# A change to a kernel

A Trainium2 kernel in raw Bass for eight cores. Each change is traced through the code before it is run; then its result is given, and at the end why.

## The inputs

From the reference program:

~~~python
D_MODEL = 1024
BATCH = 8
SEQ = 4096
DEPTH = 1
HEAD_DIM = 64
MIX_WIDTH = D_MODEL
ATTN_WIDTH = MIX_WIDTH // 2
SGU_WIDTH = MIX_WIDTH - ATTN_WIDTH
N_Q_HEADS = ATTN_WIDTH // HEAD_DIM
N_KV_HEADS = 2
Q_PER_KV = N_Q_HEADS // N_KV_HEADS
KV_WIDTH = N_KV_HEADS * HEAD_DIM
N_SGU_HEADS = 8
SGU_HEAD_DIM = SGU_WIDTH // N_SGU_HEADS
WINDOW = 128
BLOCK = 128
CHUNK = 128
NORM_EPS = 1e-5
NEG_INF = -1e30
SPLIT_SIZES = (ATTN_WIDTH, KV_WIDTH, KV_WIDTH, ATTN_WIDTH, SGU_WIDTH, SGU_WIDTH, SGU_WIDTH)
IN_WIDTH = sum(SPLIT_SIZES)
kernel_name = "hybrid_swa_sink_gmlp_parallel_heads"
def setup_inputs(seed: int = 0) -> dict:
    key = jax.random.key(seed)
    ks = jax.random.split(key, 12)
    f32 = jnp.float32
    x = jax.random.normal(ks[0], (BATCH, SEQ, D_MODEL), f32)
    norm_g = 1.0 + 0.02 * jax.random.normal(ks[1], (DEPTH, D_MODEL), f32)
    w_in = jax.random.normal(ks[2], (DEPTH, D_MODEL, IN_WIDTH), f32) * D_MODEL ** -0.5
    b_in = 0.02 * jax.random.normal(ks[3], (DEPTH, IN_WIDTH), f32)
    attn_sinks = 0.5 * jax.random.normal(ks[4], (DEPTH, N_Q_HEADS), f32)
    sgu_ln_g = 1.0 + 0.02 * jax.random.normal(ks[5], (DEPTH, SGU_WIDTH), f32)
    sgu_ln_b = 0.02 * jax.random.normal(ks[6], (DEPTH, SGU_WIDTH), f32)
    sgu_w = jax.random.normal(ks[7], (DEPTH, N_SGU_HEADS, CHUNK, CHUNK), f32) * CHUNK ** -0.5
    sgu_b = 1.0 + 0.02 * jax.random.normal(ks[8], (DEPTH, N_SGU_HEADS, CHUNK), f32)
    w_out = jax.random.normal(ks[9], (DEPTH, MIX_WIDTH, D_MODEL), f32) * MIX_WIDTH ** -0.5
    b_out = 0.02 * jax.random.normal(ks[10], (DEPTH, D_MODEL), f32)
    final_norm_g = 1.0 + 0.02 * jax.random.normal(ks[11], (D_MODEL,), f32)
    return {"x": x, "norm_g": norm_g, "w_in": w_in, "b_in": b_in,
            "attn_sinks": attn_sinks, "sgu_ln_g": sgu_ln_g, "sgu_ln_b": sgu_ln_b,
            "sgu_w": sgu_w, "sgu_b": sgu_b, "w_out": w_out, "b_out": b_out,
            "final_norm_g": final_norm_g}
~~~

## The kernel

This version passes the check below. Parts that the changes do not touch are left out, as marked.

~~~python
from contextlib import ExitStack
import itertools
import numpy as np
import ml_dtypes
import concourse.bass as bass
import concourse.mybir as mybir
from concourse.bass_utils import run_bass_kernel_spmd
F32 = mybir.dt.float32
BF16 = mybir.dt.bfloat16
AF = mybir.ActivationFunctionType
ALU = mybir.AluOpType
D = 1024
T = 4096
NCORES = 8
NT = T // 128
NS = T // 512
EPS = 1e-5
NCB = 22
CB_U, CB_VS, CB_ZS, CB_ZA, CB_Q, CB_K, CB_V = 0, 4, 8, 12, 16, 20, 21
PA_G, PA_BIAS, PA_ID, PA_W = 0, 8, 30, 94
PB_SINK, PB_LNB, PB_LNG, PB_BV, PB_MK, PB_MC, PB_W = 0, 4, 8, 12, 140, 332, 396
BLK_X, BLK_Y, BLK_Z = (0, 3), (1, 4), (2, 5)
S_BANK, V_BANK = 0, 4
POOL_W = ()
X1_BEHIND = (15, 16, 17, 18)
STIR = (24, 4)
LAST_PARTS = (512, 384, 128)
def build_program():
    nc = bass.Bass("TRN2", target_bir_lowering=False)
    def din(name, shape, dt=F32):
        return nc.dram_tensor(name, list(shape), dt, kind="ExternalInput").ap()
# ... lines 32 to 41 left out
    out_d = nc.dram_tensor("out", [T, D], F32, kind="ExternalOutput").ap()
    wout_v = wout_d.rearrange("(k p) c -> k p c", p=128)
    def x_rows(n):
        return x_d[n * 128:(n + 1) * 128, :]
    def out_rows(n):
        return out_d[n * 128:(n + 1) * 128, :]
    with ExitStack() as es:
        def sb(name, shape, dt):
            return es.enter_context(nc.sbuf_tensor(name, list(shape), dt))
        def sem(name):
            return es.enter_context(nc.semaphore(name))
# ... lines 53 to 66 left out
        PT = sb("PT", [128, 2, 1536], BF16)
        ET = sb("ET", [128, 2, 1536], BF16)
        LR = sb("LR", [128, 2, 512], F32)
# ... lines 70 to 75 left out
        WT = sb("WT_bf", [128, 8, 128], BF16)
# ... lines 77 to 94 left out
        pp = es.enter_context(nc.psum_tensor("pp", [128, 8, 512], F32))
# ... lines 96 to 116 left out
        d_mx = [sem(f"d_mx{i}") for i in range(4)]
        d_xt = [sem(f"d_xt{i}") for i in range(4)]
        d_wo = [sem(f"d_wo{i}") for i in range(8)]
        d_pa, d_pb, d_bvs, d_wT, d_bsB, d_bout, d_gf = (sem(n) for n in ("d_pa", "d_pb", "d_bvs", "d_wT", "d_bsB", "d_bout", "d_gf"))
        d_o = [sem(f"d_o{i}") for i in range(4)]
        d_end, d_end0, d_end1 = [sem(f"d_end{i}") for i in range(2, 6)], sem("d_end0"), sem("d_end1")
        at, used = {}, [0] * 8
        def bank(b):
            return pp[:, b, :]
        def stage(cb):
            i = cb % 8
            return xe[:, i, :] if i < 4 else mix32[:, (i - 4) * D:(i - 3) * D]
        def landed(cb):
            i = cb % 8
            return (d_xe[i] if i < 4 else d_mx[i - 4]), 16 * (cb // 8 + 1)
        def converted(cb):
            if cb in POOL_W:
                return s_wp, POOL_W.index(cb) + 1
            return s_wd, cb + 1 - sum(p < cb for p in POOL_W)
        def wide(st, tt):
            return xT[:, st % 2, :, tt * 128:(tt + 1) * 128]
        def kslot(n):
            return (n // 4 % 3) * 4 + n % 4
        def rsx_of(st, tt):
            return 4 * st + tt + 1 if st < 2 else 7 + st
        def blk(i):
            return slice(i * 256, (i + 1) * 256)
        def tensor(e):
            issued = {"scores": 0, "products": 0}
            def banks_free(banks):
                for b in banks:
                    if used[b]:
                        e.wait_ge(done[b], used[b])
            def take(name, b):
                used[b] += 1
                at[name] = (b, used[b])
                if used[b] > 1:
                    e.wait_ge(done[b], used[b] - 1)
                if b < V_BANK and issued["scores"]:
                    e.wait_ge(s_et, issued["scores"])
                if V_BANK <= b < V_BANK + 2 and issued["products"]:
                    e.wait_ge(s_ma, issued["products"])
            def stir(count):
                for _ in range(count):
                    e.matmul(bank(0), lhsT=zsT[:, 0, 0:128], rhs=zsT[:, 0, :], start=True, stop=True)
            def transposes(st, tt, b):
                take(("T", st, tt), b)
                e.wait_ge(s_xnd, 4 * st + tt + 1)
                out = bank(b).bitcast(BF16).rearrange("p (c t) -> p c t", c=8)
                for c in range(8):
                    i = e.transpose(out[:, c, :], xn[:, tt % 3, c * 128:(c + 1) * 128], ident)
                i.then_inc(full[b], 1)
            def need_w(cb):
                s, v = converted(cb)
                e.wait_ge(s, v)
            def need_xT(st, tt):
                if st < 2:
                    b, k = at["T", st, tt]
                    e.wait_ge(done[b], k)
                else:
                    e.wait_ge(d_xt[tt], 16 * (st - 1))
            def fm(name, st, cb, b):
                take((name, st), b)
                for k in range(8):
                    i = e.matmul(bank(b), lhsT=w_all[:, cb, k, :], rhs=xT[:, st % 2, k, :], start=(k == 0), stop=(k == 7))
                i.then_inc(full[b], 1)
            def by_tile(c, b, first, last):
                if first == 0:
                    take((f"u{c}", 0), b)
                    need_w(CB_U + c)
                for tt in range(first, last):
                    if c == 0:
                        need_xT(0, tt)
                    for k in range(8):
                        i = e.matmul(bank(b)[:, tt * 128:(tt + 1) * 128], lhsT=w_all[:, CB_U + c, k, :],
                                     rhs=xT[:, 0, k, tt * 128:(tt + 1) * 128], start=(k == 0), stop=(k == 7))
                if last == 4:
                    i.then_inc(full[b], 1)
            def vs_by_block():
                for tt in range(4):
                    take((f"vs{tt}", 0), 4 + tt)
                for c in range(4):
                    need_w(CB_VS + c)
                    for tt in range(4):
                        for k in range(8):
                            i = e.matmul(bank(4 + tt)[:, c * 128:(c + 1) * 128], lhsT=xT[:, 0, k, tt * 128:(tt + 1) * 128],
                                         rhs=w_all[:, CB_VS + c, k, :], start=(k == 0 and c == 0), stop=(k == 7),
                                         skip_group_check=True)
                        if c == 3:
                            i.then_inc(full[4 + tt], 1)
            def vs(st, tt, b):
                take((f"vs{tt}", st), b)
                for k in range(8):
                    i = e.matmul(bank(b), lhsT=wide(st, tt)[:, k, :], rhs=w_all[:, CB_VS:CB_VS + 4, k, :], start=(k == 0), stop=(k == 7))
                i.then_inc(full[b], 1)
            def values(st, b):
                take(("v", st), b)
                for tt in range(4):
                    for k in range(8):
                        i = e.matmul(bank(b)[:, tt * 128:(tt + 1) * 128], lhsT=wide(st, tt)[:, k, :], rhs=w_all[:, CB_V, k, :],
                                     start=(k == 0 and tt == 0), stop=(k == 7), skip_group_check=True)
                i.then_inc(full[b], 1)
            def scores(n):
                st, j = n // 4, n % 4
                if n:
                    e.wait_ge(s_et, n)
                banks_free(range(S_BANK, S_BANK + 4))
                issued["scores"] += 1
                if j == 0:
                    for name in ("q0", "q1", "q2", "q3", "k"):
                        b, k = at[name, st]
                        e.wait_ge(done[b], k)
                cur, prev = kslot(n), kslot(n - 1) if n else kslot(n)
                def quarter(i, g, slot, qh, keys, part):
                    r, q0 = slice(g * 64, (g + 1) * 64), j * 128 + qh * 64
                    return e.matmul(pp[part * 64:(part + 1) * 64, S_BANK + i // 3 * 2 + i % 3 // 2, i % 3 % 2 * 256:(i % 3 % 2 + 1) * 256],
                                    lhsT=kT[r, slot, keys * 64:(keys + 1) * 64], rhs=qT[r, st % 2, :, q0:q0 + 64],
                                    start=True, stop=True, skip_group_check=True)
                def kind_z(g):
                    quarter(BLK_Z[g], g, cur, 0, 0, 0)
                    return quarter(BLK_Z[g], g, prev, 1, 1, 1)
                def kind_x(g):
                    quarter(BLK_X[g], g, cur, 1, 0, 0)
                    return quarter(BLK_X[g], g, cur, 1, 1, 1)
                def kind_y(g):
                    quarter(BLK_Y[g], g, prev, 0, 0, 0)
                    return quarter(BLK_Y[g], g, prev, 0, 1, 1)
                kind_x(0), kind_x(1)
                kind_y(0), kind_y(1)
                kind_z(0)
                kind_z(1).then_inc(s_sc, 1)
            def products(n):
                p2, cur, prev = n % 2, kslot(n), kslot(n - 1)
                banks_free((V_BANK, V_BANK + 1))
                issued["products"] += 1
                if n == 0:
                    e.wait_ge(s_mk, 1)
                else:
                    e.wait_ge(s_fd, 2 * n)
                    e.wait_ge(s_ma, n)
                if n % 4 == 0:
                    b, k = at["v", n // 4]
                    e.wait_ge(done[b], k)
                def half(qh, what, g):
                    return pp[g * 64:(g + 1) * 64, V_BANK + qh, what * 256:(what + 1) * 256]
                def weights(what, slot, r, g):
                    return ones64[r, :] if what else v_r[r, slot, g * 64:(g + 1) * 64]
                for what in range(1 if n else 2):
                    for kh, slot in ((0, cur), (1, prev)) if n else ((0, cur),):
                        r = slice(kh * 64, (kh + 1) * 64)
                        for g in range(2):
                            e.matmul(half(kh, what, g), lhsT=weights(what, slot, r, g), rhs=PT[r, p2, blk(BLK_Z[g])], start=what == 0,
                                     stop=False, skip_group_check=True)
                for what in range(2):
                    for qh, where, slot in ((1, BLK_X, cur), (0, BLK_Y, prev)) if n else ((1, BLK_X, cur),):
                        for g in range(2):
                            i = e.matmul(half(qh, what, g), lhsT=weights(what, slot, slice(0, 128), g),
                                         rhs=(ET if what and n else PT)[:, p2, blk(where[g])],
                                         start=n == 0 and what == 0, stop=True, skip_group_check=True)
                i.then_inc(s_pv, 1)
            def mix(st, jj, b):
                take((f"mix{jj}", st), b)
                if jj == 0:
                    e.wait_ge(s_vl, 4 * st + 4)
                for pc in range(4):
                    for hh in range(2):
                        i = e.matmul(bank(b)[hh * 64:(hh + 1) * 64, pc * 128:(pc + 1) * 128], lhsT=vln[:, pc, (2 * jj + hh) * 64:(2 * jj + hh + 1) * 64],
                                     rhs=WT[:, 2 * jj + hh, :], start=(pc == 0), stop=True, skip_group_check=True)
                i.then_inc(full[b], 1)
            def cmat(b):
                take("cmat", b)
                e.wait_ge(s_WT, 1)
                for jj in range(4):
                    for hh in range(2):
                        i = e.matmul(bank(b)[hh * 64:(hh + 1) * 64, jj * 128:(jj + 1) * 128], lhsT=ones64[:, :], rhs=WT[:, 2 * jj + hh, :],
                                     start=(jj == 0), stop=True, skip_group_check=True)
                i.then_inc(full[b], 1)
            def out(n, hf, b, c0, width):
# ... lines 295 to 303 left out
                i.then_inc(full[b], 1)
            def half_out(n, hf, b):
                out(n, hf, b, 512 * hf, 512)
            e.wait_ge(s_zero, 1)
# ... lines 308 to 321 left out
            for c in range(4):
                need_w(CB_ZS + c)
                fm(f"zs{c}", 0, CB_ZS + c, c)
            for c in range(4):
                need_w(CB_ZA + c)
                fm(f"za{c}", 0, CB_ZA + c, 4 + c)
            need_w(CB_Q)
            fm("q0", 0, CB_Q, 0)
            transposes(1, 0, 6)
            need_w(CB_Q + 1)
            fm("q1", 0, CB_Q + 1, 1)
            transposes(1, 1, 7)
            need_xT(1, 0)
            vs(1, 0, 6)
            need_w(CB_Q + 2)
            fm("q2", 0, CB_Q + 2, 2)
            need_w(CB_Q + 3)
            fm("q3", 0, CB_Q + 3, 3)
            transposes(1, 2, 7)
            need_xT(1, 1)
            vs(1, 1, 6)
            need_w(CB_K)
            fm("k", 0, CB_K, 4)
            transposes(1, 3, 7)
            need_w(CB_V)
            values(0, 5)
            cmat(4)
            scores(0)
            need_xT(1, 2)
            vs(1, 2, 7)
            scores(1)
            need_xT(1, 3)
            fm("q0", 1, CB_Q, 6)
            products(0)
            fm("q1", 1, CB_Q + 1, 7)
            fm("q2", 1, CB_Q + 2, 6)
            scores(2)
            fm("q3", 1, CB_Q + 3, 7)
            products(1)
            mix(0, 0, 6)
            fm("k", 1, CB_K, 7)
            scores(3)
            mix(0, 1, 6)
            values(1, 7)
            products(2)
            mix(0, 2, 6)
            fm("u0", 1, CB_U, 0)
            fm("u1", 1, CB_U + 1, 1)
            mix(0, 3, 6)
            fm("u2", 1, CB_U + 2, 2)
            products(3)
            vs(1, 3, 3)
            fm("u3", 1, CB_U + 3, 7)
            fm("zs0", 1, CB_ZS, 6)
            fm("zs1", 1, CB_ZS + 1, 0)
            fm("zs2", 1, CB_ZS + 2, 1)
            fm("zs3", 1, CB_ZS + 3, 2)
            fm("za0", 1, CB_ZA, 3)
            fm("za1", 1, CB_ZA + 1, 4)
            fm("za2", 1, CB_ZA + 2, 5)
            fm("za3", 1, CB_ZA + 3, 7)
            scores(4)
            for st in range(1, NS - 1):
                n, o, x1 = 4 * st, 4 * (st - 1), st + 1
                for tt in range(4):
                    need_xT(x1, tt)
                fm("q0", x1, CB_Q, 6)
                if st == 1:
                    fm("q1", x1, CB_Q + 1, 7)
                scores(n + 1)
                if st == 1:
                    fm("q2", x1, CB_Q + 2, 6)
                products(n)
                mix(st, 0, 7)
                if st > 1:
                    fm("q1", x1, CB_Q + 1, 6)
                    fm("q2", x1, CB_Q + 2, 0)
                if st == 1:
                    for k in range(8):
                        e.wait_ge(d_wo[k], 16)
                if st == 1:
                    fm("q3", x1, CB_Q + 3, 0)
                half_out(o, 0, 1)
                half_out(o, 1, 6)
                scores(n + 2)
                products(n + 1)
                mix(st, 1, 7)
                if st > 1:
                    fm("q3", x1, CB_Q + 3, 6)
                fm("k", x1, CB_K, 0 if st > 1 else 6)
                half_out(o + 1, 0, 1)
                half_out(o + 1, 1, 6)
                scores(n + 3)
                products(n + 2)
                mix(st, 2, 7)
                values(x1, 6)
                half_out(o + 2, 0, 0)
                half_out(o + 2, 1, 1)
                half_out(o + 3, 0, 6)
                scores(n + 4)
                products(n + 3)
                mix(st, 3, 7)
                half_out(o + 3, 1, 6)
                fm("u0", x1, CB_U, 0)
                fm("u1", x1, CB_U + 1, 1)
                vs(x1, 0, 7)
                fm("u2", x1, CB_U + 2, 2)
                vs(x1, 1, 3)
                fm("u3", x1, CB_U + 3, 6)
                vs(x1, 2, 4)
                vs(x1, 3, 5)
                fm("zs0", x1, CB_ZS, 7)
                fm("zs1", x1, CB_ZS + 1, 0)
                fm("zs2", x1, CB_ZS + 2, 1)
                fm("zs3", x1, CB_ZS + 3, 2)
                fm("za0", x1, CB_ZA, 3)
                fm("za1", x1, CB_ZA + 1, 4)
                fm("za2", x1, CB_ZA + 2, 0)
                fm("za3", x1, CB_ZA + 3, 7)
            st, o = NS - 1, 4 * (NS - 2)
            n = 4 * st
            half_out(o, 0, 6)
            scores(n + 1)
            products(n)
            mix(st, 0, 7)
            half_out(o, 1, 6)
            half_out(o + 1, 0, 0)
            mix(st, 1, 7)
            half_out(o + 1, 1, 6)
            scores(n + 2)
            products(n + 1)
            mix(st, 2, 7)
            half_out(o + 2, 0, 6)
            half_out(o + 2, 1, 0)
            half_out(o + 3, 0, 6)
            mix(st, 3, 7)
            scores(n + 3)
            products(n + 2)
            half_out(o + 3, 1, 7)
            half_out(n, 0, 0)
            half_out(n, 1, 6)
            half_out(n + 1, 0, 7)
            products(n + 3)
            half_out(n + 1, 1, 1)
            half_out(n + 2, 0, 2)
            half_out(n + 2, 1, 3)
            out(n + 3, 0, 0, 0, 512)
            out(n + 3, 1, 7, 512, 384)
            out(n + 3, 2, 6, 896, 128)
        def scalar(e):
            warmed = itertools.count(1)
            def warm(func):
                c = next(warmed)
                e.activation(out=dmy[:, c:c + 1], in_=dmy[:, 0:1], func=func)
            squared = {"x": 0, "o": 0, "last": None}
            def into_junk(which):
                if squared["last"]:
                    e.wait_ge(s_sqx if squared["last"] == "x" else s_sqo, squared[squared["last"]])
                squared[which] += 1
                squared["last"] = which
            def square_x(st, tt):
                e.wait_ge(d_xa[tt], 16 * (st + 1))
                into_junk("x")
                e.activation(out=junk[:], in_=xa[:, tt, :], func=AF.Square, accum_out=st_ss[:, st % 2, tt:tt + 1]).then_inc(s_sqx, 1)
            def copy_T(st, tt):
                b, k = at["T", st, tt]
                e.wait_ge(full[b], k)
                e.activation(out=wide(st, tt), in_=bank(b).bitcast(BF16).rearrange("p (c t) -> p c t", c=8), func=AF.Copy).then_inc(done[b], 1)
            def fm(name, st, cb, dst, func):
                b, k = at[name, st]
                e.wait_ge(full[b], k)
                e.activation(out=dst, in_=bank(b), func=func, bias=bias_fm[:, cb:cb + 1]).then_inc(done[b], 1)
            def q(st, c):
                fm(f"q{c}", st, CB_Q + c, qT[:, st % 2, c, :], AF.Identity)
            def k(st):
                ks = (st % 3) * 4
                fm("k", st, CB_K, kT[:, ks:ks + 4, :].rearrange("p a b -> p (a b)"), AF.Identity)
            def gelu_u(st, c):
                if st:
                    e.wait_ge(s_ms, 4 * (st - 1) + c + 1)
                fm(f"u{c}", st, CB_U + c, uT[:, c, :], AF.Gelu)
            def gelu_vs(st, tt):
                b, k = at[f"vs{tt}", st]
                e.wait_ge(done[b], k)
                vb = tt
                e.activation(out=vs_f[:, vb, :], in_=vs_f[:, vb, :], func=AF.Gelu).then_inc(s_gv, 1)
            def silu_zs(st, c):
                if st:
                    e.wait_ge(s_uz, 4 * (st - 1) + c + 1)
                fm(f"zs{c}", st, CB_ZS + c, zsT[:, c, :], AF.Silu)
            def silu_za(st, c):
                if st and c == 0:
                    e.wait_ge(s_za, 4 * st)
                fm(f"za{c}", st, CB_ZA + c, zaT[:, c, :], AF.Silu)
            def exp_s(n):
                e.wait_ge(s_sc, n + 1)
                if n > 1:
                    e.wait_ge(s_pv, n - 1)
                e.activation(out=ET[:, n % 2, :].rearrange("p (g b) -> p g b", g=2),
                             in_=pp[:, S_BANK:S_BANK + 4, :].rearrange("p (g a) b -> p g (a b)", g=2)[:, :, 0:768], func=AF.Exp,
                             scale=0.125).then_inc(s_et, 1)
# ... lines 523 to 545 left out
            square_x(0, 3)
            copy_T(0, 2)
            copy_T(0, 3)
            for c in range(4):
                gelu_u(0, c)
# ... lines 551 to 560 left out
            silu_za(0, 1)
            square_x(1, 1)
            silu_za(0, 2)
            silu_za(0, 3)
            q(0, 0)
            copy_T(1, 0)
            square_x(1, 2)
            warm(AF.Exp)
            q(0, 1)
            copy_T(1, 1)
            square_x(1, 3)
            e.wait_ge(d_pb, 16)
            e.activation(out=esink[:], in_=sinks, func=AF.Exp).then_inc(s_es, 1)
            q(0, 2)
            q(0, 3)
            copy_T(1, 2)
            k(0)
            copy_T(1, 3)
            e.wait_ge(s_es, 1)
            exp_s(0)
            exp_s(1)
            q(1, 0)
            inverse(0)
            q(1, 1)
            q(1, 2)
            exp_s(2)
            q(1, 3)
            inverse(1)
            k(1)
            exp_s(3)
            square_x(2, 0)
            square_x(2, 1)
            inverse(2)
# ... lines 594 to 615 left out
            silu_za(1, 3)
            for st in range(1, NS - 1):
                n, o, x1 = 4 * st, 4 * (st - 1), st + 1
                more = st + 3 < NS
                warm(AF.Exp)
                if st == 1:
# ... lines 622 to 627 left out
                if st > 1:
                    q(x1, 1)
                    q(x1, 2)
                else:
                    q(x1, 3)
                    square_x(3, 2)
# ... lines 634 to 700 left out
        LAST = NT - 1
# ... lines 702 to 728 left out
            e.wait_ge(s_gfm, 1)
            e.wait_ge(s_root, 8)
            e.activation(out=last_x, in_=last_x, func=AF.Copy, scale=st_fr[:, 3:4]).then_inc(s_yl, 1)
            e.wait_ge(s_yl, 1)
            e.dma_start(out=out_rows(LAST)[:, 0:512], in_=last_x).then_inc(d_end0, 16)
        def vector(e):
            def convert(cb):
                s, v = landed(cb)
                e.wait_ge(s, v)
                e.tensor_tensor(out=w_all[:, cb, :, :], in0=stage(cb).rearrange("p (k c) -> p k c", k=8),
                                in1=gcol.unsqueeze(2).to_broadcast([128, 8, 128]), op=ALU.mult).then_inc(s_wd, 1)
            def scale_x(st, tt):
                e.wait_ge(s_rsx, rsx_of(st, tt))
                if st or tt == 3:
                    ot, ow = (st, 0) if tt == 3 else (st - 1, tt or 3)
                    if ot > 1:
                        e.wait_ge(d_xt[ow], 16 * (ot - 1))
                    else:
                        b, k = at["T", ot, ow]
                        e.wait_ge(full[b], k)
                e.tensor_scalar(out=xn[:, tt % 3, :], in0=xa[:, tt, :], scalar1=st_rs[:, st % 2, tt:tt + 1], scalar2=None,
                                op0=ALU.mult).then_inc(s_xnd, 1)
            def copy_T(st, tt):
                b, k = at["T", st, tt]
                e.wait_ge(full[b], k)
                e.tensor_copy(out=wide(st, tt), in_=bank(b).bitcast(BF16).rearrange("p (c t) -> p c t", c=8)).then_inc(done[b], 1)
            def q(st, c):
                b, k = at[f"q{c}", st]
                e.wait_ge(full[b], k)
                e.tensor_scalar(out=qT[:, st % 2, c, :], in0=bank(b), scalar1=bias_fm[:, CB_Q + c:CB_Q + c + 1], scalar2=None,
                                op0=ALU.add).then_inc(done[b], 1)
            def v(st):
                b, k = at["v", st]
                ks = (st % 3) * 4
                e.wait_ge(full[b], k)
                e.tensor_tensor(out=v_r[:, ks:ks + 4, :], in0=bank(b).rearrange("p (a c) -> p a c", a=4),
                                in1=bv_bc.unsqueeze(1).to_broadcast([128, 4, 128]), op=ALU.add).then_inc(done[b], 1)
            def vs_bias(st, tt):
                b, k = at[f"vs{tt}", st]
                e.wait_ge(full[b], k)
                if st:
                    e.wait_ge(s_vl, 4 * st + tt - 3)
                e.tensor_tensor(out=vs_f[:, tt, :], in0=bank(b), in1=bvs[:], op=ALU.add).then_inc(done[b], 1)
            def vs_stats(st, tt):
                t = 4 * st + tt
                e.wait_ge(s_gv, t + 1)
                e.bn_stats(out=st_bn[:, t % 4, :], in_=vs_f[:, t % 4, :]).then_inc(s_bn, 1)
            def vs_aggr(st, tt):
                t = 4 * st + tt
                e.wait_ge(s_bn, t + 1)
                e.bn_aggr(out=st_mv[:, t % 4, :], in_=st_bn[:, t % 4, :]).then_inc(s_mv, 1)
            def vs_norm(st, tt):
                t = 4 * st + tt
                if st and tt == 0:
                    b, k = at["mix3", st - 1]
                    e.wait_ge(full[b], k)
                e.wait_ge(s_lr, t + 1)
                e.tensor_scalar(out=vln[:, tt, :], in0=vs_f[:, t % 4, :], scalar1=st_mv[:, t % 4, 0:1], scalar2=st_lr[:, t % 4:t % 4 + 1],
                                op0=ALU.subtract, op1=ALU.mult).then_inc(s_vl, 1)
            def gate(st, c):
# ... lines 789 to 792 left out
                e.tensor_tensor(out=uT[:, c, :], in0=uT[:, c, :], in1=zsT[:, c, :], op=ALU.mult).then_inc(s_uz, 1)
            def mixed(st, jj):
                b, k = at[f"mix{jj}", st]
                t = 4 * st + jj
                e.wait_ge(full[b], k)
                if t > 1:
                    e.wait_ge(s_ms, t - 1)
                e.scalar_tensor_tensor(out=sgt[:, jj % 2, :].rearrange("p (c t) -> p c t", c=4), in0=bank(b).rearrange("p (c t) -> p c t", c=4),
                                       scalar=lng[:, jj:jj + 1], in1=Cmat[:, jj, :].unsqueeze(1).to_broadcast([128, 4, 128]),
                                       op0=ALU.mult, op1=ALU.add).then_inc(done[b], 1)
            def mask(n):
                e.wait_ge(s_et, n + 1)
                if n > 1:
                    e.wait_ge(s_pv, n - 1)
                to, of = (t[:, n % 2, :].rearrange("p (i c q) -> p i c q", i=6, c=4) for t in (PT, ET))
                m = mask6.rearrange("p (i q) -> p i q", i=6).unsqueeze(2).to_broadcast([128, 6, 4, 64])
                e.tensor_tensor(out=to, in0=of, in1=m, op=ALU.mult).then_inc(s_mk, 1)
            def fold(n):
                e.wait_ge(s_mk, n + 1)
                for rows, where in ((slice(64, 128), BLK_X), (slice(0, 64), BLK_Y)):
                    to, z = (t[rows, n % 2, :].rearrange("p (i q) -> p i q", i=6) for t in (ET, PT))
                    pick, rest = (slice(w[0], w[1] + 1, w[1] - w[0]) for w in (where, BLK_Z))
                    e.tensor_tensor(out=to[:, pick], in0=z[:, pick], in1=z[:, rest], op=ALU.add).then_inc(s_fd, 1)
            def gated(n):
                st, j, lb = n // 4, n % 4, n % 2
                e.wait_ge(s_za, n + 1)
                if st > 1 and j == 0:
                    b, k = at["o1", 4 * (st - 2) + 3]
                    e.wait_ge(full[b], k)
                e.tensor_tensor(out=mixT[:, st % 2, 0:4, j * 128:(j + 1) * 128].rearrange("p c (h q) -> p h c q", h=2),
                                in0=pp[:, V_BANK:V_BANK + 2, 0:256].rearrange("p h (c q) -> p h c q", c=4),
                                in1=LR[:, lb, :].rearrange("p (c h q) -> p h c q", c=4, h=2), op=ALU.mult).then_inc(s_ma, 1)
            def residual(n, hf, buf, c0, width):
                b, k = at[f"o{hf}", n]
                if hf == 0 and n < NT - 4:
                    e.wait_ge(s_bo, n + 1)
                elif hf == 0:
                    e.wait_ge(s_bl, n - NT + 5)
                e.wait_ge(full[b], k)
                e.tensor_tensor(out=buf[:, n % 4, c0:c0 + width], in0=bank(b)[:, 0:width], in1=buf[:, n % 4, c0:c0 + width],
                                op=ALU.add).then_inc(done[b], 1)
            def halves(n, hf):
                residual(n, hf, xe if n < NT - 4 else xa, 512 * hf, 512)
            def with_bias(n):
                if n < NT - 4:
                    e.wait_ge(d_xe[n % 4], 48 + 16 * (n // 4 + 1))
                    if n == 0:
                        e.wait_ge(d_bout, 16)
                    e.tensor_tensor(out=xe[:, n % 4, :], in0=xe[:, n % 4, :], in1=bout[:], op=ALU.add).then_inc(s_bo, 1)
                else:
                    e.wait_ge(s_xnd, n + 1)
                    e.tensor_tensor(out=xa[:, n % 4, :], in0=xa[:, n % 4, :], in1=bout[:], op=ALU.add).then_inc(s_bl, 1)
            def normed(n):
                if n == 0:
                    e.wait_ge(d_gf, 16)
                e.wait_ge(s_fr, n + 1)
                e.scalar_tensor_tensor(out=xe[:, n % 4, :], in0=xe[:, n % 4, :], scalar=st_fr[:, n % 4:n % 4 + 1], in1=gf[:],
                                       op0=ALU.mult, op1=ALU.mult).then_inc(s_y, 1)
            def normed_last(n, c0=0, width=D):
                s = n % 4
                e.wait_ge(s_root, 2 * s + 2)
                c = slice(c0, c0 + width)
                e.scalar_tensor_tensor(out=xa[:, s, c], in0=xa[:, s, c], scalar=st_fr[:, s:s + 1], in1=gf[:, c],
                                       op0=ALU.mult, op1=ALU.mult).then_inc(s_yd, 1)
            def gates(n):
                if n == 0:
                    for c in range(4):
                        b, k = at[f"za{c}", 0]
                        e.wait_ge(done[b], k)
                e.wait_ge(s_er, n + 1)
                e.tensor_tensor(out=LR[:, n % 2, :].rearrange("p (c q) -> p c q", c=4), in0=LR[:, n % 2, :].rearrange("p (c q) -> p c q", c=4),
                                in1=zaT[:, :, n * 128:(n + 1) * 128], op=ALU.mult).then_inc(s_za, 1)
            def WT_bf():
                e.wait_ge(d_wT, 16)
                e.wait_ge(d_pb, 16)
                e.tensor_tensor(out=WT[:], in0=stage_wT, in1=mask_c.unsqueeze(1).to_broadcast([128, 8, 128]), op=ALU.mult).then_inc(s_WT, 1)
            def Cmat_of():
                b, k = at["cmat"]
                e.wait_ge(d_bsB, 16)
                e.wait_ge(full[b], k)
                for jj in range(4):
                    i = e.scalar_tensor_tensor(out=Cmat[:, jj, :], in0=bank(b)[:, jj * 128:(jj + 1) * 128], scalar=lnb[:, jj:jj + 1],
                                               in1=Cmat[:, jj, :], op0=ALU.mult, op1=ALU.add)
                i.then_inc(done[b], 1)
            e.memset(zsT[:, 0, :], 0.0).then_inc(s_zero, 1)
            e.wait_ge(d_pa, 16)
            scale_x(0, 0)
            copy_T(0, 0)
            scale_x(0, 1)
            copy_T(0, 1)
            scale_x(0, 2)
            convert(0)
            scale_x(0, 3)
            for cb in range(1, 11):
                convert(cb)
            e.wait_ge(d_bvs, 16)
            vs_bias(0, 0)
            convert(11)
            vs_bias(0, 1)
            vs_bias(0, 2)
            convert(12)
            vs_bias(0, 3)
            convert(13)
            vs_stats(0, 0)
            vs_aggr(0, 0)
            convert(14)
            vs_stats(0, 1)
            vs_aggr(0, 1)
            convert(15)
            vs_stats(0, 2)
            vs_aggr(0, 2)
            convert(16)
            scale_x(1, 0)
            convert(17)
            vs_stats(0, 3)
            vs_aggr(0, 3)
            scale_x(1, 1)
            convert(18)
            vs_norm(0, 0)
            convert(19)
            scale_x(1, 2)
            vs_bias(1, 0)
            convert(20)
            scale_x(1, 3)
            vs_norm(0, 1)
            convert(21)
            vs_bias(1, 1)
            WT_bf()
            v(0)
            Cmat_of()
            vs_norm(0, 2)
            vs_norm(0, 3)
            mask(0)
            vs_bias(1, 2)
            mask(1)
            fold(1)
            for c in range(4):
                gate(0, c)
            gates(0)
            gated(0)
            mask(2)
            fold(2)
            mixed(0, 0)
            gates(1)
            gated(1)
            mixed(0, 1)
            mask(3)
            fold(3)
            v(1)
            mixed(0, 2)
            gates(2)
            gated(2)
            with_bias(0)
            with_bias(1)
            mixed(0, 3)
            scale_x(2, 0)
            gates(3)
            gated(3)
            vs_bias(1, 3)
            scale_x(2, 1)
            scale_x(2, 2)
# ... lines 954 to 970 left out
            with_bias(2)
            for st in range(1, NS - 1):
                n, o, x1 = 4 * st, 4 * (st - 1), st + 1
                def early(tt):
# ... lines 975 to 1001 left out
                else:
                    early(2)
                    gated(n + 1)
                    halves(o + 1, 0)
                    halves(o + 1, 1)
                    early(3)
                mask(n + 3)
                fold(n + 3)
                mixed(st, 2)
                v(x1)
                gated(n + 2)
                halves(o + 2, 0)
                halves(o + 2, 1)
                if st == 1:
                    early(0)
                halves(o + 3, 0)
                normed(o)
                mask(n + 4)
                fold(n + 4)
                mixed(st, 3)
                halves(o + 3, 1)
                if st == 1:
                    early(1)
                normed(o + 1)
                if st == 1:
                    early(2)
                gated(n + 3)
                vs_bias(x1, 0)
                if st == 1:
                    early(3)
                normed(o + 2)
                vs_stats(x1, 0)
                vs_aggr(x1, 0)
                vs_bias(x1, 1)
                normed(o + 3)
                vs_norm(x1, 0)
                vs_stats(x1, 1)
                vs_aggr(x1, 1)
                vs_bias(x1, 2)
                vs_norm(x1, 1)
                vs_stats(x1, 2)
                vs_aggr(x1, 2)
                vs_bias(x1, 3)
                vs_norm(x1, 2)
                vs_stats(x1, 3)
                vs_aggr(x1, 3)
                with_bias(n)
                vs_norm(x1, 3)
                gate(x1, 0)
                gate(x1, 1)
                with_bias(n + 1)
                gate(x1, 2)
                with_bias(n + 2)
                gate(x1, 3)
                if st + 2 < NS:
                    q(st + 2, 0)
                with_bias(n + 3)
            st, o = NS - 1, 4 * (NS - 2)
            n = 4 * st
            halves(o, 0)
            mask(n + 1)
            fold(n + 1)
            mixed(st, 0)
            halves(o, 1)
            gated(n)
            halves(o + 1, 0)
            mixed(st, 1)
            halves(o + 1, 1)
            normed(o)
            mask(n + 2)
            halves(o + 2, 0)
            mixed(st, 2)
            gated(n + 1)
            halves(o + 2, 1)
            fold(n + 2)
            halves(o + 3, 0)
            mixed(st, 3)
            mask(n + 3)
            halves(o + 3, 1)
            fold(n + 3)
            gated(n + 2)
            halves(n, 0)
            normed(o + 1)
            halves(n, 1)
            normed(o + 2)
            halves(n + 1, 0)
            halves(n + 1, 1)
            gated(n + 3)
            normed(o + 3)
            normed_last(n)
            halves(n + 2, 0)
            halves(n + 2, 1)
            normed_last(n + 1)
            residual(n + 3, 0, xa, 0, 512)
            residual(n + 3, 1, xa, 512, 384)
            par = LAST % 2
            b, k = at["o2", LAST]
            width = LAST_PARTS[2]
            e.wait_ge(full[b], k)
            e.wait_ge(s_ms, NT)
            e.tensor_tensor(out=last_y, in0=bank(b)[:, 0:width], in1=xa[:, 3, D - width:], op=ALU.add).then_inc(s_lasty, 1)
            e.tensor_tensor(out=bank(b)[:, 0:width], in0=bank(b)[:, 0:width], in1=xa[:, 3, D - width:], op=ALU.add).then_inc(s_lasty, 1)
            e.wait_ge(s_lasty, 2)
            e.scalar_tensor_tensor(out=bank(b)[:, width:2 * width], in0=bank(b)[:, 0:width], scalar=1.0 / D, in1=last_y, op0=ALU.mult,
                                   op1=ALU.mult, accum_out=st_ms[:, par, 2:3]).then_inc(s_lasty, 1)
            normed_last(n + 2, 0, 512)
# ... lines 1108 to 1118 left out
        def gpsimd(e):
# ... lines 1120 to 1126 left out
            def rstd_vs(st, tt):
                t = 4 * st + tt
                v = t % 4
                e.wait_ge(s_mv, t + 1)
                e.tensor_scalar(out=st_ve[:, v:v + 1], in0=st_mv[:, v, 1:2], scalar1=1.0, scalar2=EPS, op0=ALU.mult,
                                op1=ALU.add).then_inc(s_ve, 1)
                e.wait_ge(s_ve, t + 1)
                e.tensor_tensor(out=st_lr[:, v:v + 1], in0=st_ve[:, v:v + 1], in1=nh[:, 0:1], op=ALU.pow).then_inc(s_lr, 1)
            def rstd_o(n):
                s = n % 4
                e.wait_ge(s_sqo, n + 1)
                e.tensor_scalar(out=st_fm[:, s:s + 1], in0=st_fs[:, s:s + 1], scalar1=1.0 / D, scalar2=EPS, op0=ALU.mult,
                                op1=ALU.add).then_inc(s_fm, 1)
                e.wait_ge(s_fm, n + 1)
                e.tensor_tensor(out=st_fr[:, s:s + 1], in0=st_fm[:, s:s + 1], in1=nh[:, 0:1], op=ALU.pow).then_inc(s_fr, 1)
            def sgu(st, jj):
                b, k = at[f"mix{jj}", st]
                if st > 1 and jj == 0:
                    ob, ok = at["o1", 4 * (st - 2) + 3]
                    e.wait_ge(full[ob], ok)
                e.wait_ge(s_uz, 4 * st + jj + 1)
                e.wait_ge(done[b], k)
                e.tensor_tensor(out=mixT[:, st % 2, 4 + jj, :], in0=sgt[:, jj % 2, :], in1=uT[:, jj, :], op=ALU.mult).then_inc(s_ms, 1)
            def gates(n):
                st, j, lb = n // 4, n % 4, n % 2
                if j == 0:
                    for c in range(4):
                        b, k = at[f"za{c}", st]
                        e.wait_ge(done[b], k)
                e.wait_ge(s_er, n + 1)
                e.tensor_tensor(out=LR[:, lb, :].rearrange("p (c q) -> p c q", c=4), in0=LR[:, lb, :].rearrange("p (c q) -> p c q", c=4),
                                in1=zaT[:, :, j * 128:(j + 1) * 128], op=ALU.mult).then_inc(s_za, 1)
            def load_w_out(k):
                e.dma_start(out=w_out[:, k, :], in_=wout_v[k]).then_inc(d_wo[k], 16)
# ... lines 1161 to 1179 left out
            for k in range(8):
                load_w_out(k)
            sgu(0, 0)
            sgu(0, 1)
            rstd_x(2, 0, 4)
            sgu(0, 2)
            sgu(0, 3)
            rstd_vs(1, 0)
            rstd_vs(1, 1)
            rstd_vs(1, 2)
            rstd_vs(1, 3)
            for st in range(1, NS - 1):
                n, o, x1 = 4 * st, 4 * (st - 1), st + 1
                if st > 1 and st + 2 < NS:
                    rstd_x(st + 2, 0, 4)
                gates(n)
                sgu(st, 0)
                gates(n + 1)
                if st == 1:
                    rstd_x(st + 2, 0, 4)
                sgu(st, 1)
                rstd_o(o)
                gates(n + 2)
                sgu(st, 2)
                rstd_o(o + 1)
                gates(n + 3)
                sgu(st, 3)
                rstd_o(o + 2)
                rstd_o(o + 3)
                rstd_vs(x1, 0)
                rstd_vs(x1, 1)
                rstd_vs(x1, 2)
                rstd_vs(x1, 3)
            st, o = NS - 1, 4 * (NS - 2)
            n = 4 * st
            gates(n)
            sgu(st, 0)
            rstd_o(o)
            sgu(st, 1)
            gates(n + 1)
            sgu(st, 2)
            rstd_o(o + 1)
            sgu(st, 3)
            rstd_o(o + 2)
            gates(n + 2)
            rstd_o(o + 3)
            gates(n + 3)
            e.wait_ge(s_sqo, NT - 1)
            e.tensor_scalar(out=st_fm[:, 2:3], in0=st_ms[:, LAST % 2, 3:4], scalar1=1.0 / D, scalar2=EPS, op0=ALU.mult,
                            op1=ALU.add).then_inc(s_fm, 1)
            b, k = at["o0", LAST]
            e.wait_ge(done[b], k)
            e.wait_ge(s_ms, NT)
            e.tensor_tensor(out=last_x, in0=xa[:, 3, 0:512], in1=gf[:, 0:512], op=ALU.mult).then_inc(s_gfm, 1)
        def sync(e):
            def load_x(st, tt):
                if st:
                    e.wait_ge(s_xnd, 4 * (st - 1) + tt + 1)
                e.dma_start(out=xa[:, tt, :], in_=x_rows(4 * st + tt)).then_inc(d_xa[tt], 16)
            def load_w(cb):
                if cb >= 8:
                    s, v = converted(cb - 8)
                    e.wait_ge(s, v)
                e.dma_start(out=stage(cb), in_=win_d[cb]).then_inc(landed(cb)[0], 16)
            def load_xe(n):
                s = n % 4
                if n < 4:
                    c, v = converted(16 + s)
                    e.wait_ge(c, v)
                else:
                    e.wait_ge(d_o[s], 16 * (n // 4))
                e.dma_start(out=xe[:, s, :], in_=x_rows(n)).then_inc(d_xe[s], 16)
            def turn(st, tt):
                if tt == 0:
                    b, k = at["v" if st == 2 else "za3", st - 2]
                    e.wait_ge(full[b], k)
                e.wait_ge(s_xnd, 4 * st + tt + 1)
                e.dma_start_transpose(out=wide(st, tt), in_=xn[:, tt % 3, :]).then_inc(d_xt[tt], 16)
            def store(n):
                e.wait_ge(s_y, n + 1)
                e.dma_start(out=out_rows(n), in_=xe[:, n % 4, :]).then_inc(d_o[n % 4], 16)
            for tt in range(4):
                load_x(0, tt)
            for cb in range(NCB):
                load_w(cb)
                if cb == 2:
                    e.dma_start(out=bvs[:], in_=bvs_d).then_inc(d_bvs, 16)
                if cb in X1_BEHIND:
                    load_x(1, X1_BEHIND.index(cb))
                if cb == 19:
                    e.dma_start(out=pb[:], in_=pb_d).then_inc(d_pb, 16)
            e.dma_start(out=stage_wT, in_=wT_d).then_inc(d_wT, 16)
            e.dma_start(out=Cmat[:], in_=bsB_d).then_inc(d_bsB, 16)
            for tt in range(4):
                load_x(2, tt)
            e.wait_ge(d_wo[3], 16)
            e.dma_start(out=bout[:], in_=bout_d).then_inc(d_bout, 16)
            load_xe(0)
            load_xe(1)
            load_xe(2)
            load_xe(3)
            e.dma_start(out=gf[:], in_=gf_d).then_inc(d_gf, 16)
            for tt in range(4):
                turn(2, tt)
                load_x(3, tt)
            for st in range(1, NS - 1):
                n, o = 4 * st, 4 * (st - 1)
                if st + 2 < NS:
                    for tt in range(4):
                        turn(st + 2, tt)
                        if st + 3 < NS:
                            load_x(st + 3, tt)
                        if st == 1 and tt in (0, 2):
                            store(o + tt // 2)
                if st > 1:
# ... lines 1295 to 1301 left out
                load_xe(n + 3)
            o, n = 4 * (NS - 2), 4 * (NS - 1)
            store(o)
            store(o + 1)
# ... lines 1306 to 1317 left out
            for s in range(4):
                e.wait_ge(d_o[s], 16 * (NS - 1))
                e.wait_ge(d_end[s], 16)
            e.wait_ge(d_end0, 16)
# ... lines 1322 to 1348 left out
    def words(m):
        return np.ascontiguousarray(m.astype(ml_dtypes.bfloat16)).view(f32)
# ... lines 1351 to 1359 left out
_NC_CACHE = {}
# ... lines 1361 to 1375 left out
~~~

## The check

Each version is built for the chip and then run in the instruction-level simulator with its race detector on. The run must end, and the outputs must be finite and agree with the reference within bounds. A version can fail by a data race, a semaphore race, a deadlock, NaN or inf, wrong values, a read of memory that it has not written, or a refusal by the build. The simulator fills memory that was never written with NaN and refuses most reads of bytes that still belong to an earlier tile. The race detector takes semaphore waits and drains, with what follows from them, as order. Queue order serves between TensorE's matmuls and transposes, except in the row-tile case below; on another engine it does not order a compute instruction's write after an earlier compute instruction's read, whatever the distance. It also counts as data races, when nothing orders them, two engines on one PSUM bank and 32-partition quadrant, reads included; two matmuls from different row tiles of one tiling mode into one bank and quadrant; and two Pool instructions in which different Q7 cores both read or both write the same 16 partitions, the cores being counted from each operand's start partition. A wait on an engine's compute instruction covers its earlier compute instructions. Most reads of SBUF or PSUM bytes last written under another tensor's name are refused, padding included.

## Change 1, to the kernel above

~~~diff
--- before.py
+++ after.py
@@ -135,6 +135,10 @@
             return s_wd, cb + 1 - sum(p < cb for p in POOL_W)
         def wide(st, tt):
             return xT[:, st % 2, :, tt * 128:(tt + 1) * 128]
+        def by_dma(st, tt):
+            return st > 1 or (st == 1 and tt > 1)
+        def turned(st, tt):
+            return d_xt[tt], 16 * (st if tt > 1 else st - 1)
         def kslot(n):
             return (n // 4 % 3) * 4 + n % 4
         def rsx_of(st, tt):
@@ -170,11 +174,12 @@
                 s, v = converted(cb)
                 e.wait_ge(s, v)
             def need_xT(st, tt):
-                if st < 2:
+                if by_dma(st, tt):
+                    s, v = turned(st, tt)
+                    e.wait_ge(s, v)
+                else:
                     b, k = at["T", st, tt]
                     e.wait_ge(done[b], k)
-                else:
-                    e.wait_ge(d_xt[tt], 16 * (st - 1))
             def fm(name, st, cb, b):
                 take((name, st), b)
                 for k in range(8):
@@ -337,42 +342,40 @@
             fm("q2", 0, CB_Q + 2, 2)
             need_w(CB_Q + 3)
             fm("q3", 0, CB_Q + 3, 3)
-            transposes(1, 2, 7)
             need_xT(1, 1)
-            vs(1, 1, 6)
+            vs(1, 1, 7)
             need_w(CB_K)
             fm("k", 0, CB_K, 4)
-            transposes(1, 3, 7)
             need_w(CB_V)
             values(0, 5)
+            scores(0)
             cmat(4)
-            scores(0)
             need_xT(1, 2)
-            vs(1, 2, 7)
+            vs(1, 2, 6)
             scores(1)
             need_xT(1, 3)
-            fm("q0", 1, CB_Q, 6)
+            fm("q0", 1, CB_Q, 7)
             products(0)
-            fm("q1", 1, CB_Q + 1, 7)
-            fm("q2", 1, CB_Q + 2, 6)
+            fm("q1", 1, CB_Q + 1, 6)
+            fm("q2", 1, CB_Q + 2, 7)
             scores(2)
-            fm("q3", 1, CB_Q + 3, 7)
+            fm("q3", 1, CB_Q + 3, 6)
             products(1)
-            mix(0, 0, 6)
-            fm("k", 1, CB_K, 7)
+            mix(0, 0, 7)
+            fm("k", 1, CB_K, 6)
             scores(3)
-            mix(0, 1, 6)
-            values(1, 7)
+            mix(0, 1, 7)
+            values(1, 6)
             products(2)
-            mix(0, 2, 6)
+            mix(0, 2, 7)
             fm("u0", 1, CB_U, 0)
             fm("u1", 1, CB_U + 1, 1)
-            mix(0, 3, 6)
+            mix(0, 3, 7)
             fm("u2", 1, CB_U + 2, 2)
             products(3)
             vs(1, 3, 3)
-            fm("u3", 1, CB_U + 3, 7)
-            fm("zs0", 1, CB_ZS, 6)
+            fm("u3", 1, CB_U + 3, 6)
+            fm("zs0", 1, CB_ZS, 7)
             fm("zs1", 1, CB_ZS + 1, 0)
             fm("zs2", 1, CB_ZS + 2, 1)
             fm("zs3", 1, CB_ZS + 3, 2)
@@ -437,24 +440,25 @@
                 fm("za0", x1, CB_ZA, 3)
                 fm("za1", x1, CB_ZA + 1, 4)
                 fm("za2", x1, CB_ZA + 2, 0)
+                if st == NS - 2:
+                    mix(x1, 0, 1)
+                    mix(x1, 1, 2)
                 fm("za3", x1, CB_ZA + 3, 7)
             st, o = NS - 1, 4 * (NS - 2)
             n = 4 * st
             half_out(o, 0, 6)
             scores(n + 1)
             products(n)
-            mix(st, 0, 7)
+            mix(st, 2, 7)
             half_out(o, 1, 6)
-            half_out(o + 1, 0, 0)
-            mix(st, 1, 7)
+            half_out(o + 1, 0, 7)
             half_out(o + 1, 1, 6)
             scores(n + 2)
             products(n + 1)
-            mix(st, 2, 7)
+            mix(st, 3, 7)
             half_out(o + 2, 0, 6)
-            half_out(o + 2, 1, 0)
+            half_out(o + 2, 1, 7)
             half_out(o + 3, 0, 6)
-            mix(st, 3, 7)
             scores(n + 3)
             products(n + 2)
             half_out(o + 3, 1, 7)
@@ -573,9 +577,7 @@
             e.activation(out=esink[:], in_=sinks, func=AF.Exp).then_inc(s_es, 1)
             q(0, 2)
             q(0, 3)
-            copy_T(1, 2)
             k(0)
-            copy_T(1, 3)
             e.wait_ge(s_es, 1)
             exp_s(0)
             exp_s(1)
@@ -741,8 +743,9 @@
                 e.wait_ge(s_rsx, rsx_of(st, tt))
                 if st or tt == 3:
                     ot, ow = (st, 0) if tt == 3 else (st - 1, tt or 3)
-                    if ot > 1:
-                        e.wait_ge(d_xt[ow], 16 * (ot - 1))
+                    if by_dma(ot, ow):
+                        s, v = turned(ot, ow)
+                        e.wait_ge(s, v)
                     else:
                         b, k = at["T", ot, ow]
                         e.wait_ge(full[b], k)
@@ -911,14 +914,14 @@
             vs_norm(0, 0)
             convert(19)
             scale_x(1, 2)
-            vs_bias(1, 0)
             convert(20)
             scale_x(1, 3)
+            convert(21)
+            vs_bias(1, 0)
+            WT_bf()
+            vs_bias(1, 1)
+            v(0)
             vs_norm(0, 1)
-            convert(21)
-            vs_bias(1, 1)
-            WT_bf()
-            v(0)
             Cmat_of()
             vs_norm(0, 2)
             vs_norm(0, 3)
@@ -1056,40 +1059,41 @@
                 if st + 2 < NS:
                     q(st + 2, 0)
                 with_bias(n + 3)
+                if st == NS - 2:
+                    mixed(x1, 0)
+                    mixed(x1, 1)
             st, o = NS - 1, 4 * (NS - 2)
             n = 4 * st
             halves(o, 0)
+            mixed(st, 2)
             mask(n + 1)
             fold(n + 1)
-            mixed(st, 0)
             halves(o, 1)
+            halves(o + 1, 0)
             gated(n)
-            halves(o + 1, 0)
-            mixed(st, 1)
             halves(o + 1, 1)
+            mixed(st, 3)
+            mask(n + 2)
+            fold(n + 2)
+            halves(o + 2, 0)
+            halves(o + 2, 1)
+            gated(n + 1)
             normed(o)
-            mask(n + 2)
-            halves(o + 2, 0)
-            mixed(st, 2)
-            gated(n + 1)
-            halves(o + 2, 1)
-            fold(n + 2)
             halves(o + 3, 0)
-            mixed(st, 3)
             mask(n + 3)
             halves(o + 3, 1)
             fold(n + 3)
+            normed(o + 1)
             gated(n + 2)
             halves(n, 0)
-            normed(o + 1)
             halves(n, 1)
             normed(o + 2)
             halves(n + 1, 0)
             halves(n + 1, 1)
             gated(n + 3)
             normed(o + 3)
+            halves(n + 2, 0)
             normed_last(n)
-            halves(n + 2, 0)
             halves(n + 2, 1)
             normed_last(n + 1)
             residual(n + 3, 0, xa, 0, 512)
@@ -1212,16 +1216,16 @@
                 rstd_vs(x1, 3)
             st, o = NS - 1, 4 * (NS - 2)
             n = 4 * st
+            sgu(st, 0)
+            sgu(st, 1)
             gates(n)
-            sgu(st, 0)
+            sgu(st, 2)
             rstd_o(o)
-            sgu(st, 1)
             gates(n + 1)
-            sgu(st, 2)
+            sgu(st, 3)
             rstd_o(o + 1)
-            sgu(st, 3)
+            gates(n + 2)
             rstd_o(o + 2)
-            gates(n + 2)
             rstd_o(o + 3)
             gates(n + 3)
             e.wait_ge(s_sqo, NT - 1)
@@ -1250,7 +1254,7 @@
                     e.wait_ge(d_o[s], 16 * (n // 4))
                 e.dma_start(out=xe[:, s, :], in_=x_rows(n)).then_inc(d_xe[s], 16)
             def turn(st, tt):
-                if tt == 0:
+                if st > 1 and tt == 0:
                     b, k = at["v" if st == 2 else "za3", st - 2]
                     e.wait_ge(full[b], k)
                 e.wait_ge(s_xnd, 4 * st + tt + 1)
@@ -1270,6 +1274,8 @@
                     e.dma_start(out=pb[:], in_=pb_d).then_inc(d_pb, 16)
             e.dma_start(out=stage_wT, in_=wT_d).then_inc(d_wT, 16)
             e.dma_start(out=Cmat[:], in_=bsB_d).then_inc(d_bsB, 16)
+            turn(1, 2)
+            turn(1, 3)
             for tt in range(4):
                 load_x(2, tt)
             e.wait_ge(d_wo[3], 16)
~~~

### Trace

1. Hunks in diff order.
- Helpers: `by_dma` and `turned` are new. They set the `d_xt[tt]` thresholds.
- `need_xT`: chooses between `turned` and `done[b]`.
- Tensor start-up: `transposes(1, 2, 7)` and `transposes(1, 3, 7)` go. `vs(1,1)` moves to bank 7 and `vs(1,2)` to 6, the later 6/7 uses swap, and `scores(0)` comes before `cmat(4)`.
- Tensor tail: `mix(x1,0,1)` and `mix(x1,1,2)` move into the last trip, and the tail changes banks.
- Scalar: `copy_T(1,2)` and `copy_T(1,3)` go.
- Vector `scale_x`: its wait goes through `turned`.
- Vector start-up: `convert(21)`, `vs_bias(1,0)`, `WT_bf`, `vs_bias(1,1)` and `v(0)` are reordered around `vs_norm(0,1)`.
- Vector tail: `mixed`, `halves`, `gated` and `normed` are reordered.
- Gpsimd tail: `sgu`, `gates` and `rstd_o` are reordered.
- Sync: `turn` guards its bank wait with `st > 1`, and `turn(1,2)` and `turn(1,3)` are added.

2. `d_xt` counts. For tt = 2, `turn(1,2)` brings 16, `turn(2,2)` 32 and `turn(3,2)` 48, and `turned(st,2)` asks 16*st. For tt = 0 the first turn is st = 2, and `turned(2,0)` asks 16. `turn(7,3)` ends at 112 = 16*7. The counts agree.
Can the wait for 16 be met by increments of `turn(2,2)`? That DMA waits for `s_xnd` >= 11, and `scale_x(2,2)` itself waits for `d_xt[2]` >= 16. The first DMA is therefore complete before the second is issued. For tt = 3, `scale_x(2,0)` makes the same wait on `d_xt[3]`, ahead of `scale_x(2,3)`. The Trainium skill's DMA page warns about two DMAs in flight sharing one semaphore; here they are never in flight together.

3. xn slots. `scale_x(2,0)` rewrites slot 0, last holding tile (1,3); (ot, ow) = (1,3) gives `d_xt[3]` >= 16. `scale_x(2,2)` waits for `d_xt[2]` >= 16. `scale_x(1,3)` rewrites slot 0 of (1,0) and waits for `full` of T(1,0). `scale_x(2,1)` waits for T(1,1) on `full`. Every slot's reader is waited for.

4. `turn(1,2)` writes `xT[:, 1, :, 256:384]`, whose first reader is `vs(1,2,6)` behind `need_xT(1,2)`. No earlier printed access touches those columns. The omitted `za3` wait would have had st-2 = -1, so the guard is needed. The transposes stay on the SP queue, one stream, with the same shape as the existing turns. Sync blocks on `s_xnd` >= 7 and 8; the loads those scalings need (cb up to 21, x(1,*), pb, wT, bsB) are queued ahead. No sync cycle appears here.

5. Tensor start-up banks. Bank 7: za3, T(1,1), vs(1,1), then q0(1). Bank 6: za2, T(1,0), vs(1,0), vs(1,2), then q1(1). `vs(1,1,7)` takes bank 7 after `need_xT(1,1)`, so `done[7]` covers T(1,1). `vs(1,2,6)` waits for `done[6]` from `vs_bias(1,0)`. `cmat(4)` takes bank 4 after `done[4]` of k. `q0` of st 1 in bank 7 waits for `done[7]` from `vs_bias(1,1)`. That makes the Vector order decisive.

6. Vector start-up order after the change: `vs_norm(0, 0)`, `convert(19)`, `scale_x(1, 2)`, `convert(20)`, `scale_x(1, 3)`, `convert(21)`, `vs_bias(1, 0)`, `WT_bf()`, `vs_bias(1, 1)`, `v(0)`, `vs_norm(0, 1)`, `Cmat_of()`.
The waits in `vs_bias` are `full[b]` and, `if st:`, `e.wait_ge(s_vl, 4 * st + tt - 3)`.
For (1,0) the value is 4+0-3 = 1. `vs_norm(0,0)` has been issued ahead and brings `s_vl` to 1, so it passes.
For (1,1) the value is 4+1-3 = 2. Does anything bring `s_vl` to 2 before that point? The printed increment is in `vs_norm`: `.then_inc(s_vl, 1)`. The call bringing the second is `vs_norm(0, 1)`, which now stands two calls after `vs_bias(1, 1)` on the same engine. In the version before, `vs_norm(0, 1)` preceded `vs_bias(1, 1)`, which is how the wait was met.

7. Could another engine raise `s_vl`? `vs_norm` is a Vector helper, called once per tile. `mix` waits for `s_vl` >= `4 * st + 4`, and for st 0 the four printed calls `vs_norm(0,0..3)` supply exactly 4. An additional increment elsewhere would break that count. The left-out Vector lines 954 to 970 come later on the same queue, so they cannot help either.
The wait is no mere formality: `vs_bias(1,1)` writes `vs_f[:, 1, :]`, which `vs_norm(0,1)` still has to read as `vs_f[:, t % 4, :]` with t = 1.

8. Following the stall: Vector's instruction stream stops at the wait for `s_vl` >= 2 while holding 1. The Trainium skill's overview gives each engine its own instruction stream and program counter, so `vs_norm(0,1)` behind the wait is not reached. `done[7]` for vs(1,1) never rises, and neither does `done[5]` from `v(0)`. Tensor stops at the latest at `q0` of st 1 in bank 7, or at `products(0)`. Scalar, Pool and sync then starve. No other engine's action can release Vector, so the stop holds on every schedule.

9. Remaining places, briefly. In the last trip, `mix(x1,0,1)` comes after za1 and za2. It waits for `done[1]` of zs1 and for `s_vl` >= 4*7+4 = 32, supplied by the `vs_norm(x1,3)` printed before. `mix(x1,1,2)` follows zs2 in bank 2. `mixed(x1,0)` and `mixed(x1,1)` keep the `s_ms` order jj 0 to 3. `sgu(7,0)` needs `s_uz` >= 29, given by the gates of x1, which Vector issues ahead of these `mixed` calls.
Scalar's `silu_za` for za3 comes after `mix(x1,1,2)` on Tensor and feeds `gates(n)`. Pool has `sgu(st,0)` and `sgu(st,1)` before `gates(n)`. `mixed(x1,0)` on Vector does not wait for `gates(n)`, so no cycle is seen there. Some Scalar and `gate` lines are left out and are not judged. None of this is reached.

10. Could something fail before the stall? The work ahead of it is weight conversion, the st 0 projections, T(1,0) and T(1,1), scores(0) at most, and the two new DMA turns; steps 2 to 5 found the xn slots and the two turns ordered. The new operands match forms already built. The certain fault is Vector waiting at `vs_bias(1, 1)` for an increment that lies behind it in its own queue. The forecast is a deadlock during start-up, before any output is stored.

Verdict before the run: it deadlocks (chance of passing: 2 in 100).

### Result

The version deadlocked.

~~~text
DeadlockException: Deadlock detected!
simulate(): machine quiescent with 5 timeline(s) still parked — deadlock:
  Core 0: DVE waits for an instruction of its own.
  Core 0: DVE is stuck at I-5450 (EventSemaphore, just before kernel.py:774): s_vl (Sem132) is 1 and must be >= 2. DVE I-5455 (TensorScalarPtr, kernel.py:789) would add 1, but comes 5 instructions after this wait, on the same engine; 30 more instructions would add to it.
  Core 0: PE is stuck at I-651 (EventSemaphore, just before kernel.py:186): done7 (Sem115) is 4 and must be >= 5. DVE I-5451 (TensorTensor, kernel.py:774) would add 1, but comes 1 instruction after I-5450, where DVE is stuck; 58 more instructions would add to it.
  Core 0: SP is stuck at I-7162 (EventSemaphore, just before kernel.py:1261): s_xnd (Sem136) is 8 and must be >= 9. DVE I-5535 (TensorScalarPtr, kernel.py:752) would add 1, but comes 85 instructions after I-5450, where DVE is stuck; 23 more instructions would add to it.
  Core 0: PL is stuck at I-6645 (EventSemaphore, just before kernel.py:1153): s_uz (Sem126) is 0 and must be >= 1. DVE I-5478 (TensorTensor, kernel.py:796) would add 1, but comes 28 instructions after I-5450, where DVE is stuck; 31 more instructions would add to it.
  Core 0: ACT is stuck at I-4402 (EventSemaphore, just before kernel.py:497): full7 (Sem107) is 5 and must be >= 6. PE I-659 (Matmult, kernel.py:186) would add 1, but comes 8 instructions after I-651, where PE is stuck; 57 more instructions would add to it.
~~~

## Trying a fix

Step 6 of the trace found this fault: DVE stops in vs_bias(1, 1) with s_vl at 1 and 2 required, and the increment five instructions later is vs_norm(0, 1). The repair puts that call directly before vs_bias(1, 1), keeping the wait.

~~~diff
--- before.py
+++ after.py
@@ -920,7 +920,7 @@
             vs_bias(1, 0)
             WT_bf()
+            vs_norm(0, 1)
             vs_bias(1, 1)
             v(0)
-            vs_norm(0, 1)
             Cmat_of()
             vs_norm(0, 2)
~~~

vs_norm(0, 1) raises s_vl to 2 and reads its slot of vs_f before vs_bias(1, 1) rewrites it. It needs s_lr >= 2, whose source follows the earlier vs_aggr(0, 1). Later vs_bias calls find enough counts, and no count changes. The risk is a second fault in the new DMA turns or the reordered tail, where Scalar and Pool lines are left out; the printed waits there show no cycle. Chance of passing: 85 in 100.

The patched version passed the check.

The patched version passed the check; it was not run on a chip. The pass confirms that `vs_norm(0, 1)` can be issued before `vs_bias(1, 1)`. The forecast's source for `s_lr` >= 2 guesses at a left-out Pool call. That the later `vs_bias` calls find enough counts rests on left-out lines too: `vs_bias(2, 0)` needs `s_vl` >= 5, and the `vs_norm` calls of st 1 are not printed; the pass bears it out. The patch cures the fault with no added wait, and gives up only the later place that change 1 gave `vs_norm(0, 1)`. No other `vs_bias` call printed needs mending.

## Why change 1 failed

An engine cannot pass a wait when every increment that could still meet it lies behind it in its own stream. The rule comes from the code and the message. Before the change `vs_norm(0, 1)` stood ahead of `vs_bias(1, 1)`. A chip would hang too: by the Trainium skill's overview each engine has one instruction stream, and its page on debugging hangs lists an unsatisfiable wait as a cause.

The trace in hindsight. Step 6 decided it; steps 7 and 8 excluded any other increment and followed the stall, as the message confirms.

Step 4 is false in "so the guard is needed": the old guard was `if tt == 0:`, and the new calls are `turn(1, 2)` and `turn(1, 3)`, so that wait was never entered. Its list of loads that the scalings need is too long as well: `convert(21)`, `WT_bf()` and `Cmat_of()` stand behind `scale_x(1, 3)` on Vector, and Scalar's wait for `d_pb` stands behind `square_x(1, 3)`, so by the printed lines the scalings do not need cb 21, pb, wT or bsB. This does no harm, since those loads are queued ahead all the same.

Step 9 names two banks' earlier users wrongly: in the trip zs1 is in bank 0, zs2 in bank 1 and zs3 in bank 2, so `mix(x1, 0, 1)` waits for `done[1]` of zs2, and `mix(x1, 1, 2)` follows zs3 in bank 2.

Step 10 is false in "scores(0) at most": PE reached the bank 7 wait of `q0`, so `cmat(4)`, `vs(1, 2, 6)` and `scores(1)` had been issued too.

The new transposes finished their part in the failing run: PE passed `need_xT(1, 3)`. What step 9 left unjudged in the tail lies beyond the stall; the patched version, which keeps that tail, settles it for the check.

To carry over. When calls on one engine's queue are reordered, recompute the value of each moved wait and count the increments that stand ahead of it on that same queue, together with any that other engines can still bring; here only Vector raises `s_vl`, so count `s_vl` for each `vs_bias` against the `vs_norm` calls before it.
